# A change to a kernel

A Trainium2 kernel in raw Bass. Each change is traced through the code before it is run; then its result is given, and at the end why.

## The inputs

From the reference program:

~~~python
D_MODEL = 1024
BATCH = 1
SEQ = 1024
DEPTH = 1
N_HEADS_A = 16
N_KV_A = 2
HEAD_DIM_A = 64
GROUP_A = N_HEADS_A // N_KV_A
CMP_BLOCK = 32
CMP_STRIDE = 16
CMP_HIDDEN = 128
SEL_BLOCK = 64
SEL_TOPK = 16
WINDOW = 512
Q_BLOCK = 128
N_HEADS_R = 4
KEY_DIM_R = 128
VAL_DIM_R = 256
RET_CHUNK = 128
D_FF = ((8 * D_MODEL + 767) // 768) * 256
ROPE_THETA = 10000.0
EPS = 1e-6
NEG = -1e30
BIG = 1e9
W_Q_A = N_HEADS_A * HEAD_DIM_A
W_KV_A = 3 * 2 * N_KV_A * HEAD_DIM_A
W_G_A = 3 * N_HEADS_A
W_Q_R = N_HEADS_R * KEY_DIM_R
W_K_R = N_HEADS_R * KEY_DIM_R
W_V_R = N_HEADS_R * VAL_DIM_R
W_G_R = N_HEADS_R * VAL_DIM_R
W_MERGE = 2 * D_MODEL
IN_WIDTHS = (W_Q_A, W_KV_A, W_G_A, W_Q_R, W_K_R, W_V_R, W_G_R, W_MERGE)
IN_SPLITS = tuple(int(v) for v in np.cumsum(IN_WIDTHS)[:-1])
N_IN = sum(IN_WIDTHS)
kernel_name = "nsa_retention_gated_hybrid_block"
_drawn_inputs = setup_inputs
def setup_inputs(seed: int = 0) -> dict:
    key = jax.random.key(seed)
    ks = jax.random.split(key, 20)
    f32 = jnp.float32
    L = DEPTH
    nrm = lambda k, shape, s: jax.random.normal(k, shape, f32) * s
    gain = lambda k: 1.0 + 0.1 * jax.random.normal(k, (L, D_MODEL), f32)
    cmp_in = CMP_BLOCK * HEAD_DIM_A
    return {
        "x": jax.random.normal(ks[0], (BATCH, SEQ, D_MODEL), f32),
        "g_pre_mix": gain(ks[1]),
        "w_in": nrm(ks[2], (L, D_MODEL, N_IN), D_MODEL ** -0.5),
        "cmp_pos_k": nrm(ks[3], (L, CMP_BLOCK, HEAD_DIM_A), 0.1),
        "cmp_w1_k": nrm(ks[4], (L, cmp_in, CMP_HIDDEN), cmp_in ** -0.5),
        "cmp_w2_k": nrm(ks[5], (L, CMP_HIDDEN, HEAD_DIM_A), CMP_HIDDEN ** -0.5),
        "cmp_pos_v": nrm(ks[6], (L, CMP_BLOCK, HEAD_DIM_A), 0.1),
        "cmp_w1_v": nrm(ks[7], (L, cmp_in, CMP_HIDDEN), cmp_in ** -0.5),
        "cmp_w2_v": nrm(ks[8], (L, CMP_HIDDEN, HEAD_DIM_A), CMP_HIDDEN ** -0.5),
        "w_branch_a": nrm(ks[9], (L, N_HEADS_A * HEAD_DIM_A, D_MODEL), (N_HEADS_A * HEAD_DIM_A) ** -0.5),
        "w_branch_b": nrm(ks[10], (L, N_HEADS_R * VAL_DIM_R, D_MODEL), (N_HEADS_R * VAL_DIM_R) ** -0.5),
        "w_out": nrm(ks[11], (L, D_MODEL, D_MODEL), D_MODEL ** -0.5),
        "g_post_mix": gain(ks[12]),
        "g_pre_ffn": gain(ks[13]),
        "w_ffn_gate": nrm(ks[14], (L, D_MODEL, D_FF), D_MODEL ** -0.5),
        "w_ffn_up": nrm(ks[15], (L, D_MODEL, D_FF), D_MODEL ** -0.5),
        "w_ffn_down": nrm(ks[16], (L, D_FF, D_MODEL), D_FF ** -0.5),
        "g_post_ffn": gain(ks[17]),
    }
def setup_inputs(seed=0):
    import zlib
    import numpy as np
    out = dict(_drawn_inputs(seed))
    spreads = {}
    factors = {'cmp_pos_k': 8.0}
    for name, (base, spread) in spreads.items():
        noise = np.random.default_rng([zlib.crc32(name.encode()), seed]).standard_normal(out[name].shape)
        drawn = base * np.exp(spread * noise) if base else spread * noise
        out[name] = __import__('jax').numpy.asarray(drawn.astype(out[name].dtype))
    for name, factor in factors.items():
        out[name] = (out[name] * factor).astype(out[name].dtype)
    return out
~~~

## The kernel

This version passes the check below. Parts that the changes do not touch are left out, as marked.

~~~python
from contextlib import ExitStack
import concourse.bass as bass
from concourse import mybir
F32 = mybir.dt.float32
FR = mybir.dt.float32r
ALU = mybir.AluOpType
ACT = mybir.ActivationFunctionType
AX = mybir.AxisListType
P = 128
S = 1024
D = 1024
KC = D // P
SC = S // P
HALF = 512
DH = 64
KV = 2
NCMP = 64
RH = 4
DV = 256
# ... lines 20 to 23 left out
PAIRS = 8
# ... lines 25 to 27 left out
B_PAIR = B_Q0 + 1
B_WB = B_PAIR + 3 * PAIRS
# ... lines 30 to 33 left out
def groups_of(qi):
    sel = [("sel", kb, kb * P) for kb in range(qi + 1)]
# ... lines 36 to 38 left out
def layer(nc, x_d, wst_d, norm_d, rope_a_d, rope_r_d, ret_d, mask_d, w1_d, pos_d, w2k_d, w2v_d, out_d):
# ... lines 40 to 42 left out
    with ExitStack() as ctx:
        def sem(name):
            return ctx.enter_context(nc.semaphore(name))
        def tile(scope, name, shape, dt=F32):
            return scope.enter_context(nc.sbuf_tensor(name, [P, *shape], dt))
        XH = tile(ctx, "act_hi", [KC, S], FR)
        XL = tile(ctx, "act_lo", [KC, S], FR)
# ... lines 50 to 52 left out
        ident = tile(ctx, "ident", [P])
# ... lines 54 to 58 left out
        ps = ctx.enter_context(nc.psum_tensor("ps", [P, 8, HALF], F32))
# ... lines 60 to 84 left out
        R = tile(scr, "ret_state", [DV])
        Rh = tile(scr, "ret_state_hi", [2, DV], FR)
        Rl = tile(scr, "ret_state_lo", [2, DV], FR)
# ... lines 88 to 92 left out
        rrs = tile(scr, "ret_rstd", [SC])
        scr.close()
        sca = ExitStack()
# ... lines 96 to 102 stand in the diff
        kcl = tile(sca, "cmp_keys_lo", [KV, NCMP], FR)
        vch = tile(sca, "cmp_values_hi", [KV, DH], FR)
        vcl = tile(sca, "cmp_values_lo", [KV, DH], FR)
        gates = tile(sca, "gates", [SC, 48])
        qhi = tile(sca, "q_hi", [S], FR)
        qlo = tile(sca, "q_lo", [S], FR)
        maskr = tile(sca, "masks_r", [2 * P + SC * NCMP], FR)
        identr = tile(sca, "ident_r", [P], FR)
        scf = ExitStack()
        maskf = tile(scf, "masks_f32", [2 * P + SC * NCMP + 1])
        fraw = tile(scf, "kv_raw", [2, S])
        fswp = tile(scf, "kv_swapped", [S])
        kcs = tile(scf, "cmp_in_k", [KV, S + 16])
        vcs = tile(scf, "cmp_in_v", [KV, S + 16])
        w1 = tile(scf, "cmp_w1", [2, 16, P])
        w2k = tile(scf, "cmp_w2_k_twice", [P])
        w2v = tile(scf, "cmp_w2_v", [DH])
        pos = tile(scf, "cmp_pos", [2, 16])
        hb = tile(scf, "cmp_bias", [2])
# ... lines 122 to 143 stand in the diff
        ring2 = tile(scm, "loaded_rows", [2, S])
        mt = tile(scm, "merge_gate", [2, S])
        scm1 = ExitStack()
        YH = tile(scm1, "mix_hi", [KC, S], FR)
        YL = tile(scm1, "mix_lo", [KC, S], FR)
        tmp = tile(scm1, "branch_gated", [S])
        scm1.close()
        xn2 = tile(scm, "x_mid_normed", [2, D])
        sg = tile(scm, "silu_gate", [S])
        ff = tile(scm, "ffn_hidden", [S])
        FH = tile(scm, "ffn_hidden_hi", [2, S], FR)
        FL = tile(scm, "ffn_hidden_lo", [2, S], FR)
# ... lines 156 to 169 left out
        block = ctx.enter_context(nc.Block())
        def matmul3(out, wh_, wl_, xh_, xl_, first, last):
            nc.tensor.matmul(out, wh_, xh_, start=first, stop=False)
            nc.tensor.matmul(out, wh_, xl_, start=False, stop=False)
            return nc.tensor.matmul(out, wl_, xh_, start=False, stop=last)
        def t_job(pe, slot, n, xh, xl, bank, k_ready=None):
            pe.wait_ge(block_split, n)
            for k in range(KC):
# ... lines 178 to 180 left out
                for w, x in ((w_h, xh), (w_h, xl), (w_l, xh)):
                    for half in range(2):
                        mm = nc.tensor.matmul(ps[:, bank + half, :], w, x[:, k, half * HALF:(half + 1) * HALF],
                                              start=(k == 0 and w is w_h and x is xh),
                                              stop=(k == KC - 1 and w is w_l))
            mm.then_inc(blocks_multiplied, 1)
        s1_sq, s1_ms, s1_rms, s1_rstd = sem("s1_sq"), sem("s1_ms"), sem("s1_rms"), sem("s1_rstd")
        s1_xn, s1_tr, s1_hi, s1_lo = sem("s1_xn"), sem("s1_tr"), sem("s1_hi"), sem("s1_lo")
        def norm_T_act(act, hi, tr, hi_sem):
            for t in range(2 * SC):
                s, g = divmod(t, 2)
                act.wait_ge(tr, t + 1)
                nc.scalar.activation(hi[:, 4 * g:4 * g + 4, s * P:(s + 1) * P],
                                     ps[:, t % 4, :].rearrange("p (k n) -> p k n", k=4), ACT.Copy).then_inc(hi_sem, 1)
# ... lines 195 to 204 left out
        def norm_lo(dve, s, hi, lo, hi_sem, lo_sem):
            for g in range(2):
                t = 2 * s + g
                dve.wait_ge(hi_sem, t + 1)
                at = (slice(None), slice(4 * g, 4 * g + 4), slice(s * P, (s + 1) * P))
                nc.vector.tensor_tensor(lo[at], ps[:, t % 4, :].rearrange("p (k n) -> p k n", k=4),
                                        hi[at].bitcast(F32), ALU.subtract).then_inc(lo_sem, 1)
        def norm_T_pe(pe, rows, xn_sem, tr, lo_sem):
            for t in range(2 * SC):
# ... lines 214 to 217 left out
                for k in range(4):
                    mm = nc.tensor.transpose(ps[:, t % 4, k * P:(k + 1) * P],
# ... lines 220 to 373 left out
        def ret_dve(dve):
# ... lines 375 to 377 left out
            with dve.Fori(0, RH) as h:
# ... lines 379 to 440 left out
                for e in range(2):
                    for q in range(2):
                        dve.wait_ge(r_yt, h * 4 + (2 * e + q + 1))
                        at = slice(q * HALF, (q + 1) * HALF)
# ... lines 445 to 447 left out
        a_vcs, a_kcs, a_kk = sem("a_cmp_v_in"), sem("a_cmp_k_in"), sem("a_keys_placed")
        a_pad, a_mask = sem("a_pad"), sem("a_mask")
        a_hi, a_lo, a_vh, a_vl = sem("a_key_hi"), sem("a_key_lo"), sem("a_value_hi"), sem("a_value_lo")
# ... lines 451 to 457 left out
        def fixed_pe(pe):
# ... lines 459 to 463 left out
            for j in range(4):
                pe.wait_ge(block_split, B_KV + 5 + j)
                for k2 in range(2):
                    k = 2 * j + k2
                    for s in range(SC):
                        if k == 0 and s % 2 == 0:
                            pe.wait_ge(a_raw, s // 2 + 1)
                        at = slice(k2 * HALF, k2 * HALF + 304)
                        mm = matmul3(ps[:, bank_of(s), 0:304], XH[:, k, s * P:(s + 1) * P], XL[:, k, s * P:(s + 1) * P],
                                     wh[:, j % 2, at], wl[:, j % 2, at], k == 0, k == KC - 1)
                mm.then_inc(blocks_multiplied, 1)
# ... lines 475 to 478 left out
            for t, (src, ready) in enumerate(((kcs, a_kcs), (vcs, a_vcs))):
                pe.wait_ge(ready, 64)
                for jj in range(16):
                    mm = nc.tensor.matmul(ps[:, 4 + t, 0:P].rearrange("p (v n) -> p v n", v=KV), w1[:, t, jj, :],
                                          src[:, :, 2 * jj:2 * jj + 16 * (NCMP - 1) + 1:16],
                                          start=(jj == 0), stop=(jj == 15))
                mm.then_inc(a_mlp, 1)
                for jj in range(16):
                    mm = nc.tensor.matmul(ps[:, 6, t:t + 1], w1[:, t, jj, :], pos[:, t, jj:jj + 1],
                                          start=(jj == 0), stop=(jj == 15))
                mm.then_inc(a_mlp, 1)
# ... lines 490 to 494 left out
            for v in range(KV):
                mm = nc.tensor.matmul(ps[0:NCMP, 0, v * DH:(v + 1) * DH], hid[:, 1, v * NCMP:(v + 1) * NCMP], w2v[:],
                                      start=True, stop=True)
            mm.then_inc(a_cmp, 1)
# ... lines 499 to 502 left out
        def place_cmp(act, dst, src, done):
            for v in range(KV):
                act.dma_start(dst[0:64, v, 0:S], src[64 * v:64 * v + 64, :]).then_inc(done, 16)
                act.dma_start(dst[64:128, v, 0:S - 1], src[64 * v:64 * v + 64, 1:S]).then_inc(done, 16)
        def place_keys(act, br):
# ... lines 508 to 514 stand in the diff
            act.wait_ge(r_y_stored, 16 * (RH + 1))
            for dst, src in ((acos[:], rope_a_d[0]), (asin[:], rope_a_d[1]), (maskf[:], mask_d),
# ... lines 517 to 519 left out
            nc.scalar.activation(fraw[:, 0, :], two_banks(4), ACT.Copy).then_inc(a_raw, 1)
            act.wait_ge(a_raw, 1)
            swap32(act, fswp, fraw[:, 0, :], a_swp)
            act.wait_ge(blocks_multiplied, B_KV + 2)
            nc.scalar.activation(fraw[:, 1, :], two_banks(6), ACT.Copy).then_inc(a_raw, 1)
# ... lines 525 to 530 left out
            nc.scalar.activation(fraw[:, 0, :], two_banks(0), ACT.Copy).then_inc(a_raw, 1)
            act.wait_ge(a_raw, 3)
            swap32(act, fswp, fraw[:, 0, :], a_swp)
            act.wait_ge(blocks_multiplied, B_KV + 4)
            act.wait_ge(a_vcs, 64)
            nc.scalar.activation(fraw[:, 1, :], two_banks(2), ACT.Copy).then_inc(a_raw, 1)
            act.wait_ge(a_rope, 6)
            nc.scalar.activation(qhi[:], fraw[:, 0, :], ACT.Copy).then_inc(a_hi, 1)
            act.wait_ge(a_raw, 4)
            swap32(act, fswp, fraw[:, 1, :], a_swp)
            act.wait_ge(a_hi, 1)
# ... lines 542 to 548 stand in the diff
            place_keys(act, 1)
            act.wait_ge(blocks_multiplied, B_KV + 8)
            for g, b in ((0, 4), (1, 0)):
                nc.scalar.activation(Vh[:, 4 * g:4 * g + 4, :], ps[:, b:b + 4, 0:256], ACT.Copy).then_inc(a_vh, 1)
            for g, b in ((0, 4), (1, 0)):
                act.wait_ge(a_vl, g + 1)
                nc.scalar.activation(gates[:, 4 * g:4 * g + 4, :], ps[:, b:b + 4, 256:304], ACT.Sigmoid)\
                    .then_inc(a_gate, 1)
            for t in range(2):
                act.wait_ge(a_mlp, 4)
                nc.scalar.activation(hb[:, t:t + 1], ps[:, 6, t:t + 1], ACT.Copy).then_inc(a_hb, 1)
# ... lines 560 to 563 left out
            nc.scalar.activation(kch[:].rearrange("p v n -> p (v n)"), ps[:, 7, 0:P], ACT.Copy).then_inc(a_chi, 1)
# ... lines 565 to 567 left out
        def rope_dve(x, y, count):
            nc.vector.tensor_tensor(x, x, acos[:], ALU.mult).then_inc(a_rope, 1)
            nc.vector.tensor_tensor(y, y, asin[:], ALU.mult).then_inc(a_rope, 1)
            nc.vector.wait_ge(a_rope, count + 2)
            nc.vector.tensor_tensor(x, x, y, ALU.add).then_inc(a_rope, 1)
        def fixed_dve(dve):
# ... lines 574 to 580 left out
            nc.vector.tensor_copy(identr[:], ident[:]).then_inc(a_mask, 1)
            dve.wait_ge(a_swp, 64)
            rope_dve(fraw[:, 0, :], fswp[:], 0)
# ... lines 584 to 600 stand in the diff
                                    kch[:].rearrange("p v n -> p (v n)").bitcast(F32), ALU.subtract).then_inc(a_clo, 1)
            dve.wait_ge(a_chi, 2)
            nc.vector.tensor_tensor(vcl[0:NCMP].rearrange("p v n -> p (v n)"), ps[0:NCMP, 0, 0:P],
                                    vch[0:NCMP].rearrange("p v n -> p (v n)").bitcast(F32), ALU.subtract)\
                .then_inc(a_clo, 1)
            nc.vector.memset(Pw[:, :, 5 * P + NCMP:6 * P], 0.0).then_inc(a_pad, 1)
        UNITS = 2 * SC
        GROUPS = [groups_of(u // 2) for u in range(UNITS)]
        GOFF = [sum(len(g) for g in GROUPS[:u]) for u in range(UNITS + 1)]
# ... lines 610 to 622 stand in the diff
        att_s, att_mx, att_nm, att_exp = sem("att_scores"), sem("att_max"), sem("att_neg_max"), sem("att_exp")
        att_tr, att_hi, att_lo, att_pv = sem("att_turned"), sem("att_pt_hi"), sem("att_pt_lo"), sem("att_pv")
        att_c, att_og, att_y = sem("att_weights"), sem("att_gated_sem"), sem("att_y_rows")
        att_yt, att_yc, y_stored = sem("att_y_turned"), sem("att_y_copied"), sem("y_att_stored")
        def fill_pe(pe, base, done, slot0, m0, m1):
            for m in range(m0, m1):
                blk, half, r = m // 48, m // 24 % 2, m % 24
                k, pas = divmod(r, 3)
                slot = (slot0 + blk) % 2
                if r == 0:
                    if half == 0:
                        pe.wait_ge(block_split, base + (blk + 1))
                    pe.wait_ge(fill_out, done + (2 * blk + half))
                w = (wl if pas == 2 else wh)[:, slot, k * P:(k + 1) * P]
                x = (XL if pas == 1 else XH)[:, k, half * HALF:(half + 1) * HALF]
# ... lines 638 to 647 stand in the diff
                    nc.tensor.matmul(out[:, col:col + w], identr[:], m, start=False, stop=False)
# ... lines 649 to 662 stand in the diff
                a, b = (lo + 4 * g) * P, (lo + min(nb, 4 * g + 4)) * P
# ... lines 664 to 679 stand in the diff
                probs = Ps if kind == "sel" else Pw
# ... lines 681 to 707 stand in the diff
            fixed_pe(pe)
            pe.wait_ge(a_clo, 2)
            pe.wait_ge(block_split, B_Q0 + 1)
            for half in range(2):
                for k in range(KC):
                    if half == 1 and k == 0:
                        pe.wait_ge(fill_out, 1)
                    w_h, w_l = wh[:, 0, k * P:(k + 1) * P], wl[:, 0, k * P:(k + 1) * P]
                    at = slice(half * HALF, (half + 1) * HALF)
# ... lines 717 to 744 stand in the diff
            blk, half = divmod(j, 2)
            at = slice(half * HALF, (half + 1) * HALF)
            if half == 0:
                act.wait_ge(fill_half, n * 3 + (blk + 2))
            else:
                act.wait_ge(blocks_multiplied, n * 3 + (B_PAIR + blk + 1))
            if blk == 0:
# ... lines 752 to 757 stand in the diff
                nc.scalar.activation(fm[:], ps[:, F_BANK, :], ACT.Copy).then_inc(fill_out, 1)
                act.wait_ge(fill_out, n * 6 + (2 * blk + half + 3))
# ... lines 760 to 770 stand in the diff
            else:
                act.wait_ge(att_nm, n * 32 + (2 * u + 2))
# ... lines 773 to 798 stand in the diff
            nc.scalar.sem_inc(y_stored, 16)
            act.wait_ge(a_pad, 7)
            for half in range(2):
# ... lines 802 to 805 left out
                nc.scalar.activation(raw[:, half * HALF:(half + 1) * HALF], ps[:, F_BANK, :], ACT.Copy)\
                    .then_inc(fill_out, 1)
# ... lines 808 to 838 stand in the diff
                nc.vector.reduce_max(mx[:, p, 1:2], two_banks(0)[:, 0:(qi + 1) * P], AX.X).then_inc(att_mx, 1)
                dve.wait_ge(att_mx, n * 48 + (3 * u + 1))
                nc.vector.tensor_scalar(nm[:, p, 1:2], mx[:, p, 1:2], -ATT_SCALE, None, ALU.mult).then_inc(att_nm, 1)
            else:
                w = (min(qi, 4) + 1) * P
                dve.wait_ge(att_s, n * 32 + (2 * u + 2))
                nc.vector.reduce_max(mx[:, p, 2:3], two_banks(2)[:, 0:w], AX.X).then_inc(att_mx, 1)
                nc.vector.reduce_max(mx[:, p, 0:1], ps[:, 3, P:P + NCMP], AX.X).then_inc(att_mx, 1)
# ... lines 847 to 901 stand in the diff
            tt(qhi[:], raw[:], zero[:].to_broadcast([P, S]), ALU.add).then_inc(q_steps, 1)
            pool.wait_ge(q_steps, r * 4 + 4)
# ... lines 904 to 910 stand in the diff
                for kv in range(KV):
                    n = i * 2 + kv
                    for j in range(3):
                        if j == 2:
                            rope_pool(pool, n + 1)
                            pool.wait_ge(q_asm, n * 64 + 64)
                            rope_pool_split(pool, n + 1)
                        b = B_PAIR + 1 + 3 * kv + j
# ... lines 919 to 933 left out
        def merge_job(pe, slot, n, xh, xl, bank, ready):
            pe.wait_ge(block_split, n)
            for k in range(KC):
                pe.wait_ge(m_lo, ready + k + 1)
                w_h, w_l = wh[:, slot, k * P:(k + 1) * P], wl[:, slot, k * P:(k + 1) * P]
                for w, x in ((w_h, xh), (w_h, xl), (w_l, xh)):
                    for half in range(2):
                        mm = nc.tensor.matmul(ps[:, bank + half, :], w, x[:, k, half * HALF:(half + 1) * HALF],
                                              start=(k == 0 and w is w_h and x is xh),
                                              stop=(k == KC - 1 and w is w_l))
            mm.then_inc(blocks_multiplied, 1)
        def merge_act(act):
            act.wait_ge(q_asm, (PAIRS + 1) * 64)
            act.wait_ge(y_stored, (PAIRS + 1) * 16)
            act.wait_ge(m_stored, (4 * PAIRS + 1) * 16)
# ... lines 949 to 952 left out
            def split_y(k):
                act.wait_ge(m_ld[k % 2], 16 * (k // 2 + 1))
                dst = YH if k < KC else XH
                nc.scalar.activation(dst[:, k % KC, :], ring2[:, k % 2, :], ACT.Copy).then_inc(m_hi, 1)
# ... lines 957 to 1071 left out
        def ffn_gate_up_pe(pe, c, b, slot, first=False):
# ... lines 1073 to 1078 left out
        def ffn_down_pe(pe, c, odd, b, slot, first=False):
# ... lines 1080 to 1132 left out
        def ffn_add_dve(dve, c, down_block, t, first=False):
# ... lines 1134 to 1170 left out
        def _(sp):
# ... lines 1172 to 1183 left out
        def _(pool):
            nc.gpsimd.memset(zero[:], 0.0).then_inc(zero_set, 1)
            pool.wait_ge(zero_set, 1)
            def split(slot, b, loads, reused=True):
# ... lines 1188 to 1193 left out
                nc.gpsimd.tensor_tensor(wl[:, slot, :], wraw[:, slot, :], wh[:, slot, :].bitcast(F32),
                                        ALU.subtract).then_inc(block_split, 1)
# ... lines 1196 to 1201 left out
            first = B_WB + 1
# ... lines 1203 to 1207 left out
        def _(pe):
# ... lines 1209 to 1214 left out
        def _(act):
            act.dma_start(ident[:], norm_d[4, :, 0:P]).then_inc(consts_loaded, 16)
# ... lines 1217 to 1223 left out
        def _(dve):
# ... lines 1225 to 1229 left out
def kernel(**inputs):
# ... lines 1231 to 1237 left out
    wq, wkv, wg, wqr, wkr, wvr, wgr, wm = (w_in[:, e - w:e] for e, w in zip(ends, widths))
    def t_blocks(w):
        return list(w.reshape(KC, P, -1, P).transpose(2, 1, 0, 3).reshape(-1, P, 1024))
    def row_blocks(w, n):
        per = 1024 // n
        return list(w.reshape(KC // per, per, P, n).transpose(0, 2, 1, 3).reshape(-1, P, 1024))
# ... lines 1244 to 1250 stand in the diff
    for h in range(RH):
        blocks += row_blocks(wvr[:, h * DV:(h + 1) * DV], DV) + [qr[h], kr[h], gr[2 * h], gr[2 * h + 1]]
    blocks += [kv[0], kv[1], kv[2], kv[4]] + row_blocks(vsg, HALF)
    blocks.append(q[0])
    for n in range(PAIRS):
        blocks += [q[order[min(n + 1, PAIRS - 1)]], m[KC + n], m[n]]
    blocks += t_blocks(a["w_branch_b"][0])
    blocks += t_blocks(a["w_branch_a"][0].reshape(PAIRS, P, D)[order].reshape(D, D))
# ... lines 1259 to 1309 left out
    for name in arrays:
        arrays[name] = np.ascontiguousarray(arrays[name])
        args.append(nc.dram_tensor(name, arrays[name].shape, F32, kind="ExternalInput").ap())
    args.append(nc.dram_tensor("out", (S, D), F32, kind="ExternalOutput").ap())
# ... lines 1314 to 1316 left out
~~~

## The check

Each version is built for the chip and then run in the instruction-level simulator with its race detector on. The run must end, and the outputs must be finite and agree with the reference within bounds. A version can fail by a data race, a semaphore race, a deadlock, NaN or inf, wrong values, a read of memory that it has not written, or a refusal by the build. The simulator fills memory that was never written with NaN and refuses most reads of bytes that still belong to an earlier tile.

## Change 1, to the kernel above

~~~diff
--- before.py
+++ after.py
@@ -96,7 +96,7 @@
         acos = tile(sca, "att_cos", [S])
         asin = tile(sca, "att_sin", [S])
         kk = tile(sca, "keys_hi_twice", [2, KV, S], FR)
-        kl = tile(sca, "keys_lo", [2, KV, S], FR)
+        kl = tile(sca, "keys_lo", [2, S], FR)
         Vh = tile(sca, "values_hi", [SC, 2 * KV * DH], FR)
         Vl = tile(sca, "values_lo", [SC, 2 * KV * DH], FR)
         kch = tile(sca, "cmp_keys_hi", [KV, NCMP], FR)
@@ -122,22 +122,22 @@
         hid = fswp[:, 0:2 * P].rearrange("p (t n) -> p t n", t=2)
         scf.close()
         raw = tile(sca, "q_raw", [S])
-        swp = tile(sca, "q_swapped", [S])
-        qst = tile(sca, "q_hi_over_lo", [2, S], FR)
+        swp = qlo[:].bitcast(F32)
+        qst = tile(sca, "q_hi_over_lo", [2, 2, S], FR)
         Ps = tile(sca, "probs_sel", [2, S])
         Pw = tile(sca, "probs_win_cmp", [2, 6 * P])
-        PTh = tile(sca, "probs_T_hi", [2, HALF], FR)
-        PTl = tile(sca, "probs_T_lo", [2, HALF], FR)
+        PTh = tile(sca, "probs_T_hi", [3, HALF], FR)
+        PTl = tile(sca, "probs_T_lo", [3, HALF], FR)
         fm = tile(sca, "merge_half", [HALF])
         yT = tile(sca, "att_y_T", [S])
         yn = tile(sca, "att_y", [2, P])
-        og = tile(sca, "att_gated", [3, 2, DH])
+        og = tile(sca, "att_gated", [3, DH])
         mx = tile(sca, "row_max", [2, 3])
         nm = tile(sca, "neg_max", [2, 3])
-        ls = tile(sca, "row_sum", [2, 3, 2])
-        lm = tile(sca, "row_sum_held", [6])
-        li = tile(sca, "row_sum_inv", [6])
-        rg = tile(sca, "row_weight", [6])
+        ls = tile(sca, "row_sum", [2, 3])
+        lm = tile(sca, "row_sum_held", [2, 3])
+        li = tile(sca, "row_sum_inv", [2, 3])
+        rg = tile(sca, "row_weight", [2, 3])
         sca.close()
         scm = ExitStack()
         x2 = tile(scm, "x_mid", [SC, D])
@@ -508,7 +508,6 @@
             for v in range(KV):
                 for a in range(2):
                     act.dma_start(kk[64 * a:64 * a + 64, br, v, :].bitcast(F32), qhi[64 * v:64 * v + 64, :].bitcast(F32)).then_inc(a_kk, 16)
-                act.dma_start(kl[0:64, br, v, :].bitcast(F32), qlo[64 * v:64 * v + 64, :].bitcast(F32)).then_inc(a_kk, 16)
         def two_banks(b):
             return ps[:, b:b + 2, :].rearrange("p a n -> p (a n)")
         def fixed_act(act):
@@ -542,7 +541,7 @@
             act.wait_ge(a_lo, 1)
             place_keys(act, 0)
             act.wait_ge(a_rope, 9)
-            act.wait_ge(a_kk, 96)
+            act.wait_ge(a_kk, 64)
             nc.scalar.activation(qhi[:], fraw[:, 1, :], ACT.Copy).then_inc(a_hi, 1)
             act.wait_ge(a_hi, 2)
             act.wait_ge(a_lo, 2)
@@ -584,17 +583,17 @@
             dve.wait_ge(a_swp, 128)
             rope_dve(fraw[:, 0, :], fswp[:], 3)
             dve.wait_ge(a_hi, 1)
-            nc.vector.tensor_tensor(qlo[:], fraw[:, 0, :], qhi[:].bitcast(F32), ALU.subtract).then_inc(a_lo, 1)
+            nc.vector.tensor_tensor(kl[:, 0, :], fraw[:, 0, :], qhi[:].bitcast(F32), ALU.subtract).then_inc(a_lo, 1)
             dve.wait_ge(a_swp, 192)
             rope_dve(fraw[:, 1, :], fswp[:], 6)
             dve.wait_ge(a_hi, 2)
-            nc.vector.tensor_tensor(qlo[:], fraw[:, 1, :], qhi[:].bitcast(F32), ALU.subtract).then_inc(a_lo, 1)
+            nc.vector.tensor_tensor(kl[:, 1, :], fraw[:, 1, :], qhi[:].bitcast(F32), ALU.subtract).then_inc(a_lo, 1)
             for g, b in ((0, 4), (1, 0)):
                 dve.wait_ge(a_vh, g + 1)
                 nc.vector.tensor_tensor(Vl[:, 4 * g:4 * g + 4, :], ps[:, b:b + 4, 0:256],
                                         Vh[:, 4 * g:4 * g + 4, :].bitcast(F32), ALU.subtract).then_inc(a_vl, 1)
             dve.wait_ge(a_gate, 2)
-            first = gates[:, 0, :].rearrange("p (n b h) -> p n b h", b=3, h=2)[:, :, 0, :]
+            first = gates[:, 0, :].rearrange("p (m b) -> p m b", b=3)[:, :, 0]
             nc.vector.tensor_scalar(first, first, maskf[:, VALID:VALID + 1], None, ALU.mult).then_inc(a_gv, 1)
             dve.wait_ge(a_chi, 1)
             nc.vector.tensor_tensor(kcl[:].rearrange("p v n -> p (v n)"), ps[:, 7, 0:P],
@@ -610,13 +609,25 @@
         NG = GOFF[-1]
         FILL = 3 * 48
         BR = {"cmp": 0, "sel": 1, "win": 2}
+        UNIT_OF = [u_ for u_ in range(UNITS) for _ in GROUPS[u_]]
+        WIN0 = [len([g_ for g_ in GROUPS[u_] if g_[0][0] == "sel"]) for u_ in range(UNITS)]
+        assert NG % 2 == 0
+        SHARE = [9 - 1.7 * len(g_) for gs in GROUPS for g_ in gs]
+        FILL_TO, FILL_AT = [], []
+        for s_ in range(NG):
+            last_ = FILL_TO[-1] if s_ else 0
+            want_ = int((FILL - 24) * sum(SHARE[:s_ + 1]) / sum(SHARE) + 0.5)
+            FILL_TO.append(min(want_, (last_ // 24 + 1) * 24))
+            if FILL_TO[-1] % 24 == 0 and FILL_TO[-1] > last_:
+                FILL_AT.append(s_)
+        assert len(FILL_AT) == 5 and FILL_AT[-1] < NG and FILL_TO[-1] == FILL - 24
+        GATED_AT = [GOFF[u_ + 1] + 1 for u_ in range(UNITS)]
+        Y_AT = [GOFF[2 * q_ + 2] + 2 for q_ in range(SC)]
         TURNS = []
-        for u_ in range(UNITS):
-            TURNS += [("g", GOFF[u_] + g_) for g_ in range(len(GROUPS[u_]))]
-            if u_ >= 2 and u_ % 2 == 0:
-                TURNS.append(("y", u_ // 2 - 1))
+        for s_ in range(NG):
+            TURNS += [("g", s_)] + ([("y", Y_AT.index(s_))] if s_ in Y_AT else [])
         TURNS.append(("y", SC - 1))
-        assert NG % 2 == 0 and len(TURNS) % 2 == 0
+        assert len(TURNS) % 2 == 0
         O_BANK, F_BANK, T_BANK = 6, 7, 4
         q_swp, q_steps, q_roped, q_asm = sem("q_swapped"), sem("q_rope_steps"), sem("q_roped"), sem("q_placed")
         fill_half, fill_out, m_stored = sem("fill_half"), sem("fill_out"), sem("merge_logits_stored")
@@ -638,10 +649,11 @@
                 mm = nc.tensor.matmul(ps[:, F_BANK, :], w, x, start=(r == 0), stop=(r == 23))
                 if r == 23:
                     mm.then_inc(blocks_multiplied if half else fill_half, 1)
-        def scores_pe(pe, n, kv, u):
-            qi, h = divmod(u, 2)
-            q2 = qst[:, h, qi * P:(qi + 1) * P]
-            q1 = qst[0:64, h, qi * P:(qi + 1) * P]
+        def scores_pe(pe, n, kv0, u, part):
+            kv, (qi, h) = (kv0 + u // UNITS) % KV, divmod(u % UNITS, 2)
+            q2 = qst[:, kv, h, qi * P:(qi + 1) * P]
+            own = slice(64 * kv, 64 * kv + 64)
+            q1 = qst[own, kv, h, qi * P:(qi + 1) * P]
             def block(out, k_hi, k_lo, masks):
                 nc.tensor.matmul(out, q2, k_hi, start=True, stop=False)
                 for col, w, m in masks:
@@ -649,14 +661,14 @@
                 return nc.tensor.matmul(out, q1, k_lo, start=False, stop=True)
             diag, edge = maskr[:, 0:P], maskr[:, P:2 * P]
             if u >= 1:
-                pe.wait_ge(att_exp, n * 48 + (3 * u - 2))
-            for g in range(qi // 4 + 1):
-                a, b = g * HALF, min((g + 1) * HALF, (qi + 1) * P)
-                mm = block(ps[:, g, 0:b - a], kk[:, 0, kv, a:b], kl[0:64, 0, kv, a:b],
-                           [(qi % 4 * P, P, diag)] if g == qi // 4 else [])
-            mm.then_inc(att_s, 1)
-            if u >= 1:
-                pe.wait_ge(att_exp, n * 48 + 3 * u)
+                pe.wait_ge(att_exp, n * 48 + (3 * u - 2 if part == 0 else 3 * u))
+            if part == 0:
+                for g in range(qi // 4 + 1):
+                    a, b = g * HALF, min((g + 1) * HALF, (qi + 1) * P)
+                    mm = block(ps[:, g, 0:b - a], kk[:, 0, kv, a:b], kl[own, 0, a:b],
+                               [(qi % 4 * P, P, diag)] if g == qi // 4 else [])
+                mm.then_inc(att_s, 1)
+                return
             lo = max(0, qi - 4)
             nb = qi - lo + 1
             for g in range((nb + 3) // 4):
@@ -664,16 +676,17 @@
                 masks = [(0, P, edge)] if qi >= 4 and g == 0 else []
                 if g == (nb - 1) // 4:
                     masks.append(((nb - 1) % 4 * P, P, diag))
-                block(ps[:, 2 + g, 0:b - a], kk[:, 1, kv, a:b], kl[0:64, 1, kv, a:b], masks)
-            block(ps[:, 3, P:P + NCMP], kch[:, kv, :], kcl[0:64, kv, :],
+                block(ps[:, 2 + g, 0:b - a], kk[:, 1, kv, a:b], kl[own, 1, a:b], masks)
+            block(ps[:, 3, P:P + NCMP], kch[:, kv, :], kcl[own, kv, :],
                   [(0, NCMP, maskr[:, CMPM + qi * NCMP:CMPM + (qi + 1) * NCMP])]).then_inc(att_s, 1)
         def bank_free(pe, n, turn):
             if turn >= 2:
                 kind, i = TURNS[turn - 2]
                 pe.wait_ge(att_lo if kind == "g" else att_yc, n * (NG if kind == "g" else SC) + (i + 1))
-        def turn_pe(pe, n, u, g):
-            turn = TURNS.index(("g", GOFF[u] + g))
-            group = GROUPS[u][g]
+        def turn_pe(pe, n, s):
+            u = UNIT_OF[s]
+            group = GROUPS[u][s - GOFF[u]]
+            turn = TURNS.index(("g", s))
             pe.wait_ge(att_exp, n * 48 + (3 * u + (1 if group[0][0] == "sel" else 3)))
             bank_free(pe, n, turn)
             for j, (kind, _, col) in enumerate(group):
@@ -681,27 +694,27 @@
                 mm = nc.tensor.transpose(ps[:, T_BANK + turn % 2, j * P:(j + 1) * P],
                                          probs[:, u % 2, col:col + P], ident[:])
             mm.then_inc(att_tr, 1)
-        def pv_pe(pe, n, kv, u, g):
+        def pv_pe(pe, n, kv, s):
+            u = UNIT_OF[s]
             qi, h = divmod(u, 2)
-            seq = GOFF[u] + g
-            if g == 0 and h == 0 and qi >= 1:
-                pe.wait_ge(att_og, n * SC + qi)
-            pe.wait_ge(att_lo, n * NG + (seq + 1))
+            if s == GOFF[u] and u >= 1:
+                pe.wait_ge(att_og, n * UNITS + u)
+            pe.wait_ge(att_lo, n * NG + (s + 1))
             last_kb = {"sel": qi, "win": qi, "cmp": None}
-            for j, (kind, kb, _) in enumerate(GROUPS[u][g]):
+            for j, (kind, kb, _) in enumerate(GROUPS[u][s - GOFF[u]]):
                 first = kind == "cmp" or kb == (0 if kind == "sel" else max(0, qi - 4))
-                out = ps[:, O_BANK, (BR[kind] * 2 + h) * DH:(BR[kind] * 2 + h + 1) * DH]
+                out = ps[:, O_BANK, (h * 3 + BR[kind]) * DH:(h * 3 + BR[kind] + 1) * DH]
                 if kind == "cmp":
                     v_h, v_l = vch[:, kv, :], vcl[:, kv, :]
                 else:
                     at = slice((BR[kind] - 1) * P + kv * DH, (BR[kind] - 1) * P + (kv + 1) * DH)
                     v_h, v_l = Vh[:, kb, at], Vl[:, kb, at]
-                mm = matmul3(out, PTh[:, seq % 2, j * P:(j + 1) * P], PTl[:, seq % 2, j * P:(j + 1) * P], v_h, v_l,
+                mm = matmul3(out, PTh[:, s % 3, j * P:(j + 1) * P], PTl[:, s % 3, j * P:(j + 1) * P], v_h, v_l,
                              first, kb == last_kb[kind])
             mm.then_inc(att_pv, 1)
         def y_pe(pe, n, qi):
             turn = TURNS.index(("y", qi))
-            pe.wait_ge(att_y, n * SC + (qi + 1))
+            pe.wait_ge(att_y, n * UNITS + (2 * qi + 2))
             bank_free(pe, n, turn)
             nc.tensor.transpose(ps[:, T_BANK + turn % 2, 0:P], yn[:, qi % 2, :], ident[:]).then_inc(att_yt, 1)
         def att_pe(pe):
@@ -717,28 +730,36 @@
                     mm = matmul3(ps[:, F_BANK, :], w_h, w_l, XH[:, k, at], XL[:, k, at], k == 0, k == KC - 1)
                 mm.then_inc(blocks_multiplied if half else fill_half, 1)
             pe.wait_ge(a_mask, 2)
-            pe.wait_ge(a_kk, 192)
+            pe.wait_ge(a_kk, 128)
+            pe.wait_ge(a_lo, 2)
             pe.wait_ge(a_pad, 7)
+            pe.wait_ge(q_asm, 64)
+            for part in range(2):
+                scores_pe(pe, 0, 0, 0, part)
             with pe.Fori(0, PAIRS // 2) as i:
                 for kv in range(KV):
                     n = i * 2 + kv
-                    pe.wait_ge(q_asm, n * 64 + 64)
-                    scores_pe(pe, n, kv, 0)
-                    filled = 0
-                    for u in range(UNITS):
-                        if u + 1 < UNITS:
-                            scores_pe(pe, n, kv, u + 1)
-                        ng = len(GROUPS[u])
-                        turn_pe(pe, n, u, 0)
-                        for g in range(ng):
-                            if g + 1 < ng:
-                                turn_pe(pe, n, u, g + 1)
-                            upto = FILL * (GOFF[u] + g + 1) // NG
-                            fill_pe(pe, n * 3 + B_PAIR, n * 6 + 2, (B_PAIR + 3 * kv) % 2, filled, upto)
-                            filled = upto
-                            pv_pe(pe, n, kv, u, g)
-                        if u >= 2 and u % 2 == 0:
-                            y_pe(pe, n, u // 2 - 1)
+                    def fill(m0, m1):
+                        fill_pe(pe, n * 3 + B_PAIR, n * 6 + 2, (B_PAIR + 3 * kv) % 2, m0, m1)
+                    for s in range(NG):
+                        u = UNIT_OF[s]
+                        g = s - GOFF[u]
+                        turn_pe(pe, n, s)
+                        if g == 0:
+                            if u == UNITS - 1:
+                                pe.wait_ge(q_asm, n * 64 + 128)
+                            scores_pe(pe, n, kv, u + 1, 0)
+                        if g == WIN0[u]:
+                            scores_pe(pe, n, kv, u + 1, 1)
+                        if s >= 2:
+                            pv_pe(pe, n, kv, s - 2)
+                        fill(FILL_TO[s - 1] if s else 0, FILL_TO[s])
+                        if s in Y_AT:
+                            y_pe(pe, n, Y_AT.index(s))
+                    pv_pe(pe, n, kv, NG - 2)
+                    fill(FILL - 24, FILL - 12)
+                    pv_pe(pe, n, kv, NG - 1)
+                    fill(FILL - 12, FILL)
                     y_pe(pe, n, SC - 1)
                     pe.wait_ge(att_yc, n * SC + SC)
         def fill_act(act, n, j):
@@ -752,6 +773,7 @@
                 nc.scalar.activation(raw[:, at], ps[:, F_BANK, :], ACT.Copy).then_inc(fill_out, 1)
                 if half == 1:
                     act.wait_ge(fill_out, n * 6 + 4)
+                    act.wait_ge(q_asm, n * 64 + 64)
                     swap32(act, swp, raw, q_swp)
             else:
                 act.wait_ge(m_stored, n * 64 + 16 * (2 * (blk - 1) + half + 1))
@@ -760,11 +782,11 @@
                 act.dma_start(ml_d[bass.ds(n + (KC if blk == 2 else 0), 1), :, at].rearrange("a p n -> p (a n)"),
                               fm[:]).then_inc(m_stored, 16)
         def exp_act(act, n, u, part):
-            qi, h = divmod(u, 2)
+            qi = u % UNITS // 2
             def exp(kind, out, src):
                 b = BR[kind]
                 nc.scalar.activation(out, src, ACT.Exp, bias=nm[:, u % 2, b:b + 1], scale=ATT_SCALE,
-                                     accum_out=ls[:, qi % 2, b, h:h + 1]).then_inc(att_exp, 1)
+                                     accum_out=ls[:, u % 2, b:b + 1]).then_inc(att_exp, 1)
             if part == 0:
                 act.wait_ge(att_nm, n * 32 + (2 * u + 1))
                 exp("sel", Ps[:, u % 2, 0:(qi + 1) * P], two_banks(0)[:, 0:(qi + 1) * P])
@@ -773,26 +795,24 @@
                 w = (min(qi, 4) + 1) * P
                 exp("win", Pw[:, u % 2, 0:w], two_banks(2)[:, 0:w])
                 exp("cmp", Pw[:, u % 2, 5 * P:5 * P + NCMP], ps[:, 3, P:P + NCMP])
-        def hi_act(act, n, u, g):
-            seq = GOFF[u] + g
-            turn = TURNS.index(("g", seq))
-            w = len(GROUPS[u][g]) * P
-            act.wait_ge(att_tr, n * NG + (seq + 1))
-            if seq >= 2:
-                act.wait_ge(att_pv, n * NG + (seq - 1))
-            nc.scalar.activation(PTh[:, seq % 2, 0:w], ps[:, T_BANK + turn % 2, 0:w], ACT.Copy).then_inc(att_hi, 1)
+        def hi_act(act, n, s):
+            u = UNIT_OF[s]
+            w = len(GROUPS[u][s - GOFF[u]]) * P
+            act.wait_ge(att_tr, n * NG + (s + 1))
+            if s >= 3:
+                act.wait_ge(att_pv, n * NG + (s - 2))
+            nc.scalar.activation(PTh[:, s % 3, 0:w], ps[:, T_BANK + TURNS.index(("g", s)) % 2, 0:w], ACT.Copy).then_inc(att_hi, 1)
         def y_act(act, n, qi):
-            turn = TURNS.index(("y", qi))
             act.wait_ge(att_yt, n * SC + (qi + 1))
             if qi == 0:
                 act.wait_ge(y_stored, n * 16 + 16)
-            nc.scalar.activation(yT[:, qi * P:(qi + 1) * P], ps[:, T_BANK + turn % 2, 0:P], ACT.Copy)\
+            nc.scalar.activation(yT[:, qi * P:(qi + 1) * P], ps[:, T_BANK + TURNS.index(("y", qi)) % 2, 0:P], ACT.Copy)\
                 .then_inc(att_yc, 1)
-        def place_q(act):
+        def place_q(act, turn):
             for h in range(2):
-                act.dma_start(qst[0:64, h, :].bitcast(F32), qhi[64 * h:64 * h + 64, :].bitcast(F32)).then_inc(q_asm, 16)
-                act.dma_start(qst[64:128, h, :].bitcast(F32), qlo[64 * h:64 * h + 64, :].bitcast(F32)).then_inc(q_asm, 16)
-        FILL_AT = [min(s_ for s_ in range(NG) if FILL * (s_ + 1) // NG >= 24 * (j + 1)) for j in range(6)]
+                for a, part in ((64 * turn, qhi), (64 - 64 * turn, qlo)):
+                    act.dma_start(qst[a:a + 64, turn, h, :].bitcast(F32),
+                                  part[64 * h:64 * h + 64, :].bitcast(F32)).then_inc(q_asm, 16)
         def att_act(act):
             fixed_act(act)
             nc.scalar.sem_inc(m_stored, 16)
@@ -808,31 +828,37 @@
             act.wait_ge(fill_out, 2)
             swap32(act, swp, raw, q_swp)
             act.wait_ge(q_roped, 1)
-            place_q(act)
+            place_q(act, 0)
+            for part in range(2):
+                exp_act(act, 0, 0, part)
             with act.Fori(0, PAIRS // 2) as i:
                 for kv in range(KV):
                     n = i * 2 + kv
-                    exp_act(act, n, 0, 0)
-                    exp_act(act, n, 0, 1)
-                    for u in range(UNITS):
-                        for g in range(max(2, len(GROUPS[u]))):
-                            if g < len(GROUPS[u]):
-                                hi_act(act, n, u, g)
-                            if g < 2 and u + 1 < UNITS:
-                                exp_act(act, n, u + 1, g)
-                            for j in range(6):
-                                at = FILL_AT[j] - GOFF[u]
-                                if 0 <= at < len(GROUPS[u]) and g == min(at + 1, len(GROUPS[u]) - 1):
-                                    fill_act(act, n, j)
-                        if u >= 2 and u % 2 == 0:
-                            y_act(act, n, u // 2 - 1)
+                    for s in range(NG):
+                        u = UNIT_OF[s]
+                        g = s - GOFF[u]
+                        if s - 1 in FILL_AT:
+                            fill_act(act, n, FILL_AT.index(s - 1))
+                        if s - 1 in Y_AT:
+                            y_act(act, n, Y_AT.index(s - 1))
+                        hi_act(act, n, s)
+                        if g == 0 and u >= 1 and len(GROUPS[u - 1]) - 1 == WIN0[u - 1]:
+                            exp_act(act, n, u, 1)
+                        if g == 1:
+                            exp_act(act, n, u + 1, 0)
+                        if g > WIN0[u] and g == len(GROUPS[u]) - 1:
+                            exp_act(act, n, u + 1, 1)
+                        if s == GOFF[UNITS - 4]:
+                            act.wait_ge(q_roped, n + 2)
+                            place_q(act, 1 - kv)
+                    if FILL_AT[-1] == NG - 1:
+                        fill_act(act, n, 4)
+                    fill_act(act, n, 5)
                     y_act(act, n, SC - 1)
                     act.wait_ge(att_yc, n * SC + SC)
                     act.dma_start(ya_d[bass.ds(n, 1)].rearrange("a p n -> p (a n)"), yT[:]).then_inc(y_stored, 16)
-                    act.wait_ge(q_roped, n + 2)
-                    place_q(act)
         def max_dve(dve, n, u, part):
-            qi = u // 2
+            qi = u % UNITS // 2
             p = u % 2
             if part == 0:
                 dve.wait_ge(att_s, n * 32 + (2 * u + 1))
@@ -847,55 +873,57 @@
                 dve.wait_ge(att_mx, n * 48 + (3 * u + 3))
                 nc.vector.tensor_scalar(nm[:, p, 0:3:2], mx[:, p, 0:3:2], -ATT_SCALE, None, ALU.mult)\
                     .then_inc(att_nm, 1)
-        def lo_dve(dve, n, u, g):
-            seq = GOFF[u] + g
-            turn = TURNS.index(("g", seq))
-            w = len(GROUPS[u][g]) * P
-            dve.wait_ge(att_hi, n * NG + (seq + 1))
-            nc.vector.tensor_tensor(PTl[:, seq % 2, 0:w], ps[:, T_BANK + turn % 2, 0:w],
-                                    PTh[:, seq % 2, 0:w].bitcast(F32), ALU.subtract).then_inc(att_lo, 1)
-        def combine_dve(dve, n, i, kv, qi):
-            dve.wait_ge(att_pv, n * NG + GOFF[2 * qi + 2])
-            nc.vector.tensor_scalar(lm[:], ls[:, qi % 2].rearrange("p b h -> p (b h)"), 1e-30, None, ALU.max)\
-                .then_inc(att_c, 1)
-            dve.wait_ge(att_c, n * 24 + (3 * qi + 1))
-            nc.vector.reciprocal(li[:], lm[:]).then_inc(att_c, 1)
-            dve.wait_ge(att_c, n * 24 + (3 * qi + 2))
-            nc.vector.tensor_tensor(rg[:], li[:], gates[:, qi, bass.ds(i * 12 + 6 * kv, 6)], ALU.mult)\
-                .then_inc(att_c, 1)
-            dve.wait_ge(att_c, n * 24 + (3 * qi + 3))
-            nc.vector.tensor_tensor(og[:].rearrange("p b h d -> p (b h) d"),
-                                    ps[:, O_BANK, 0:6 * DH].rearrange("p (c d) -> p c d", c=6),
-                                    rg[:].unsqueeze(2).to_broadcast([P, 6, DH]), ALU.mult).then_inc(att_og, 1)
-            dve.wait_ge(att_og, n * SC + (qi + 1))
-            nc.vector.tensor_reduce(yn[:, qi % 2, :], og[:].rearrange("p b h d -> p (h d) b"), AX.X, ALU.add)\
+        def lo_dve(dve, n, s):
+            u = UNIT_OF[s]
+            w = len(GROUPS[u][s - GOFF[u]]) * P
+            dve.wait_ge(att_hi, n * NG + (s + 1))
+            nc.vector.tensor_tensor(PTl[:, s % 3, 0:w], ps[:, T_BANK + TURNS.index(("g", s)) % 2, 0:w],
+                                    PTh[:, s % 3, 0:w].bitcast(F32), ALU.subtract).then_inc(att_lo, 1)
+        def weights_dve(dve, n, i, kv, u):
+            qi, h = divmod(u, 2)
+            dve.wait_ge(att_exp, n * 48 + (3 * u + 3))
+            nc.vector.tensor_scalar(lm[:, u % 2, :], ls[:, u % 2, :], 1e-30, None, ALU.max).then_inc(att_c, 1)
+            dve.wait_ge(att_c, n * 48 + (3 * u + 1))
+            nc.vector.reciprocal(li[:, u % 2, :], lm[:, u % 2, :]).then_inc(att_c, 1)
+            dve.wait_ge(att_c, n * 48 + (3 * u + 2))
+            nc.vector.tensor_tensor(rg[:, u % 2, :], li[:, u % 2, :],
+                                    gates[:, qi, bass.ds(i * 12 + (6 * kv + 3 * h), 3)], ALU.mult).then_inc(att_c, 1)
+        def gated_dve(dve, n, u):
+            qi, h = divmod(u, 2)
+            dve.wait_ge(att_pv, n * NG + GOFF[u + 1])
+            dve.wait_ge(att_c, n * 48 + (3 * u + 3))
+            nc.vector.tensor_tensor(og[:], ps[:, O_BANK, 3 * h * DH:3 * (h + 1) * DH].rearrange("p (c d) -> p c d", c=3),
+                                    rg[:, u % 2, :].unsqueeze(2).to_broadcast([P, 3, DH]), ALU.mult).then_inc(att_og, 1)
+            dve.wait_ge(att_og, n * UNITS + (u + 1))
+            nc.vector.tensor_reduce(yn[:, qi % 2, h * DH:(h + 1) * DH], og[:].rearrange("p b d -> p d b"), AX.X, ALU.add)\
                 .then_inc(att_y, 1)
         def att_dve(dve):
             fixed_dve(dve)
             dve.wait_ge(a_gv, 1)
+            for part in range(2):
+                max_dve(dve, 0, 0, part)
             with dve.Fori(0, PAIRS // 2) as i:
                 for kv in range(KV):
                     n = i * 2 + kv
-                    max_dve(dve, n, 0, 0)
-                    max_dve(dve, n, 0, 1)
-                    for u in range(UNITS):
-                        if u + 1 < UNITS:
+                    for s in range(NG):
+                        u = UNIT_OF[s]
+                        g = s - GOFF[u]
+                        lo_dve(dve, n, s)
+                        if s in GATED_AT:
+                            gated_dve(dve, n, GATED_AT.index(s))
+                        if g == 0:
                             max_dve(dve, n, u + 1, 0)
-                        if u >= 2 and u % 2 == 0:
-                            combine_dve(dve, n, i, kv, u // 2 - 1)
-                        for g in range(max(2, len(GROUPS[u]))):
-                            if g < len(GROUPS[u]):
-                                lo_dve(dve, n, u, g)
-                            if g == 0 and u + 1 < UNITS:
-                                max_dve(dve, n, u + 1, 1)
-                    combine_dve(dve, n, i, kv, SC - 1)
+                        if g == WIN0[u]:
+                            max_dve(dve, n, u + 1, 1)
+                            weights_dve(dve, n, i, kv, u)
+                    gated_dve(dve, n, UNITS - 1)
         def rope_pool(pool, r):
             tt = nc.gpsimd.tensor_tensor
             pool.wait_ge(q_swp, r * 64 + 64)
             tt(raw[:], raw[:], acos[:], ALU.mult).then_inc(q_steps, 1)
-            tt(swp[:], swp[:], asin[:], ALU.mult).then_inc(q_steps, 1)
+            tt(swp, swp, asin[:], ALU.mult).then_inc(q_steps, 1)
             pool.wait_ge(q_steps, r * 4 + 2)
-            tt(raw[:], raw[:], swp[:], ALU.add).then_inc(q_steps, 1)
+            tt(raw[:], raw[:], swp, ALU.add).then_inc(q_steps, 1)
             pool.wait_ge(q_steps, r * 4 + 3)
         def rope_pool_split(pool, r):
             tt = nc.gpsimd.tensor_tensor
@@ -904,7 +932,7 @@
             tt(qlo[:], raw[:], qhi[:].bitcast(F32), ALU.subtract).then_inc(q_roped, 1)
         def att_pool(pool, split):
             pool.wait_ge(att_consts_loaded, 7 * 16)
-            pool.wait_ge(a_kk, 192)
+            pool.wait_ge(a_kk, 128)
             rope_pool(pool, 0)
             rope_pool_split(pool, 0)
             with pool.Fori(0, PAIRS // 2) as i:
@@ -1244,7 +1272,7 @@
     q, kv = t_blocks(wq), t_blocks(wkv)
     qr, kr, gr, m = t_blocks(wqr), t_blocks(wkr), t_blocks(wgr), t_blocks(wm)
     order = [0, 4, 1, 5, 2, 6, 3, 7]
-    gate_w = wg.reshape(D, PAIRS, 2, 3)[:, order].transpose(0, 1, 3, 2).reshape(D, 48)
+    gate_w = wg.reshape(D, PAIRS, 2, 3)[:, order].reshape(D, 48)
     vsg = np.zeros((D, HALF), np.float32)
     vsg[:, 0:P], vsg[:, P:2 * P], vsg[:, 2 * P:2 * P + 48] = wkv[:, 3 * P:4 * P], wkv[:, 5 * P:6 * P], gate_w
     blocks = []
~~~

### Trace

1. Hunks in order.
- `kl` goes from [2,KV,S] to [2,S].
- `swp` becomes a view of `qlo`. `qst` gains a turn dimension, `PTh`/`PTl` get three slots, and `og`, `ls`, `lm`, `li`, `rg` become per unit.
- `place_keys` loses two `kl` DMAs per branch; the `a_kk` waits become 64 and 128.
- `fixed_dve` writes `kl` directly. The gates view changes.
- New or rebuilt tables: UNIT_OF, WIN0, SHARE, FILL_TO, FILL_AT, GATED_AT, Y_AT, TURNS.
- `scores_pe` is split into parts and reaches unit 16. `turn_pe`, `pv_pe`, `y_pe` and the PE loop are rescheduled (banks 0-7).
- `fill_act` gains a `q_asm` wait. `exp_act`, `hi_act`, `y_act`, `place_q` and the ACT loop change.
- DVE gets `weights_dve` and `gated_dve`. Pool uses `swp` without `[:]`. `gate_w` loses its transpose.

2. Keys. `qhi` rows 64v..64v+63 are head v, so `kl[:, 0, :]` holds head v's low part there, and `kl[own, 0, a:b]` reads that head. For turn 1, `place_q` puts `qhi` at a=64 and `qlo` at 0. `q2` spans both against the doubled `kk`, and `q1 = qst[own, kv, h, ...]` is the high part. Both operands start at partition 64, a legal row tile. `kcl` is computed on all partitions of bank 7 from the twice-stored w2k, so `kcl[own, kv, :]` is defined.

3. `a_kk`: two heads by two copies by 16 is 64 per branch, 128 in all. ACT waits 64 before rewriting `qhi`; Pool and PE wait 128. The PE's new read of `kl` is covered by `pe.wait_ge(a_lo, 2)`.

4. Space. `kl` drops 8192 bytes before scf. After scf the new tiles change by: `swp` -4096, `qst` +8192, `PTh`/`PTl` +4096, `og` -768, small rows near zero. The sca total falls slightly. Overlays relative to the scf base: raw 0-4096, qst 4096-20480, Ps to 28672, Pw to 34816, PTh to 40960, PTl to 47104, fm to 49152. The `Pw` memset now touches w1 (32032-48416) as well as vcs. Is w1 still being read? The memset follows `dve.wait_ge(a_chi, 2)`, which follows the last w2v matmuls, and the Trainium skill's TensorE page says matmuls complete in program order. ACT waits `a_pad` 7 before writing `raw`. The early pad writes and scr overlap lie in omitted lines.

5. `swp` over `qlo`: can a swap land while `place_q` still reads `qlo`? Initial placement gives 64, and each n adds 64 at s=GOFF[12]. `act.wait_ge(q_asm, n * 64 + 64)` therefore covers every earlier placement. Pool's `qlo` write comes after `q_steps` r*4+3 and r*4+4, so the add has finished reading `swp`. The `qhi` write waits `q_asm` n*64+64. Nothing else reads `qlo` at these times.

6. Table sizes. Groups are at most four blocks; with `PTh` HALF wide, the unit lengths come to 2,2,2,3,4,4,4,4 per qi (grouping is in omitted lines, inferred). NG=50, GOFF[12]=34. SHARE sums to 198.4. The last group has two blocks, so FILL_TO[48] is int(116.6+0.5)=117 and FILL_TO[49]=120. The cap to the next multiple of 24 forces five entries, with FILL_AT[-1]=49. The assert holds, and `if FILL_AT[-1] == NG - 1` supplies `fill_act(n, 4)`. TURNS has 50+8=58 entries, even.

7. First trip. PE issues both score parts for unit 0, DVE both maxima, ACT both exps. Step s=0: turn 0 needs `att_exp` 1, then scores(1,0) waits 1. Step s=1: turn waits 3, and scores(1,1) waits 3. ACT at s=1 issues exp(1,0), whose maximum DVE issued at s=0. At s=2, ACT issues exp(1,1) because GROUPS[0] ends at WIN0. PE turn s=3 waits `att_exp` 6. No cycle.

8. Middle and last units. For length 4, WIN0=2: scores(u+1,1) at g=2, exp(u+1,0) at g=1, exp(u+1,1) at g=3. At u=15 these give unit 16: counts n*48+49..51 and `att_s` n*32+33,34, exactly next n's unit 0. `divmod(u % UNITS, 2)` gives qi=0, with kv flipped; ACT placed turn 1-kv. The last n runs an unused unit 16, but all its reads are of valid data and both consumers execute.

9. Can the wait `q_asm` n*64+128 deadlock? PE reaches it at s=46. ACT places at s=34 after `q_roped` n+2. Pool ropes after two splits, the second presumably needing the q block finished, which happens when FILL_TO reaches 48, near s=20. Its swap is issued by `fill_act` j=1 just after. None needs ACT beyond s=34. Old readers of `qst[1-kv]` were units 0-15 of n-1, all earlier on PE than the `att_tr` ACT has observed.

10. P·V. `pv_pe(s-2)` at step s waits `att_lo` s-1. `hi_act(s)` waits `att_pv` n*NG+s-2, hence pv(s-3), the last user of slot s%3, issued at step s-1. At n's start slots 0-2 were freed, because ACT's last `y_act` follows `pv_pe(NG-1)`. DVE's `PTl` write is behind `att_hi`.

11. Bank 6. gated(u-1) runs at GOFF[u]+1 after pv(GOFF[u]-1), issued by PE in that same step before anything needing gated. pv(GOFF[u]) at GOFF[u]+2 waits `att_og` n*16+u, so PE write and DVE read never overlap. For next n's unit 0 the final y waited `att_y` n*16+16. A start flag clears bits only, and finished regions keep their data.

12. Banks 4/5. Y_AT[0]=6. The y turn's predecessor by two is g(5). The turn after next waits `att_yc`; `y_act` runs at ACT step 7 before hi(7). y_pe needs gated(1) at DVE step 5. Closed.

13. Row sums. exp(u+2) rewrites `ls[u%2]`; its `att_nm` comes from max(u+2,0), later on DVE than weights(u), whose reciprocal waited `att_c` 3u+1, so the `ls` read had completed. `rg[u%2]` is rewritten two units later, after gated(u). `mx`/`nm` are rewritten only after scores that waited the older exp. `att_c` is 3 per unit, 48 per n. Each reader waits for its producer.

14. Probabilities. `Ps[u%2]` is rewritten after `att_s` of scores(u+2,0), issued after every turn of u. `Pw` likewise through part 1. `yn[qi%2]` is rewritten after pvs issued later than y_pe(qi).

15. Fill. Chunk j waits `fill_out` n*6+2+j; ACT evacuates chunk j-1 at step FILL_AT+1 before hi. Chunk 5 waits chunk 4's evacuation, which ACT issues after the loop, without needing the tail pvs. `fill_act(5)` follows m=143, then y.

16. Gates. `gate_w` is ordered (pair, head, branch). `i*12 + (6*kv + 3*h)` selects three branches, and `[:, :, 0]` is cmp, matching BR. `og` and the bank layout `(h*3+BR)` agree.

17. Merge. `q_asm` ends at 9*64, as `merge_act` waits. The unused exps precede it on ACT.

18. Forecast: no fault found in the printed lines. The riskiest new access is the swap DMA into `qlo`, closed by `act.wait_ge(q_asm, n * 64 + 64)`; the remaining risk is omitted code such as `swap32` and the early writes into shifted tiles. A pass is expected.

Verdict before the run: it passes the check (chance of passing: 84 in 100).

### Result

The version passed the check.

## Why change 1 passed

A near version failed with a data race:

~~~text
PsumBankConflict: PSUM bank conflict (core 0): DVE READ(ps) and the earlier PE WRITE(ps) both use PSUM bank 6, partitions 0-31, and nothing orders them: the earlier instruction is PE instruction #2639 and engine DVE is only synchronized with PE instructions through #2618.
Prior Instruction I-1696 :  PE Matmult out=[dt.float32@ps_set+3264:[[4096, 128], [1, 64]]] in=[dt.float32r@cmp_values_hi_set:[[128, 128], [1, 64]], dt.float32r@probs_T_lo_set+128:[[1536, 128], [1, 128]]] start_tensor_calc=False stop_tensor_calc=True tile_size=(128, 128) tile_position=(0, 0)  update:S[att_pv]++1
[cut]
~~~

From that version to this one (the hunks that bear on the fault; 5 others are left out):

~~~diff
--- before.py
+++ after.py
@@ -622,6 +622,11 @@
                 FILL_AT.append(s_)
         assert len(FILL_AT) == 5 and FILL_AT[-1] < NG and FILL_TO[-1] == FILL - 24
-        GATED_AT = [GOFF[u_ + 1] + 2 for u_ in range(UNITS)]
-        Y_AT = [GOFF[2 * q_ + 2] + 4 for q_ in range(SC)]
+        GATED_AT = [GOFF[u_ + 1] + 1 for u_ in range(UNITS)]
+        Y_AT = [GOFF[2 * q_ + 2] + 2 for q_ in range(SC)]
+        TURNS = []
+        for s_ in range(NG):
+            TURNS += [("g", s_)] + ([("y", Y_AT.index(s_))] if s_ in Y_AT else [])
+        TURNS.append(("y", SC - 1))
+        assert len(TURNS) % 2 == 0
         O_BANK, F_BANK, T_BANK = 6, 7, 4
         q_swp, q_steps, q_roped, q_asm = sem("q_swapped"), sem("q_rope_steps"), sem("q_roped"), sem("q_placed")
@@ -689,6 +698,6 @@
             u = UNIT_OF[s]
             qi, h = divmod(u, 2)
-            if s == GOFF[u] and u >= 2:
-                pe.wait_ge(att_og, n * UNITS + (u - 1))
+            if s == GOFF[u] and u >= 1:
+                pe.wait_ge(att_og, n * UNITS + u)
             pe.wait_ge(att_lo, n * NG + (s + 1))
             last_kb = {"sel": qi, "win": qi, "cmp": None}
@@ -705,8 +714,8 @@
             mm.then_inc(att_pv, 1)
         def y_pe(pe, n, qi):
+            turn = TURNS.index(("y", qi))
             pe.wait_ge(att_y, n * UNITS + (2 * qi + 2))
-            if qi >= 1:
-                pe.wait_ge(att_yc, n * SC + qi)
-            nc.tensor.transpose(ps[:, O_BANK, 6 * DH:8 * DH], yn[:, qi % 2, :], ident[:]).then_inc(att_yt, 1)
+            bank_free(pe, n, turn)
+            nc.tensor.transpose(ps[:, T_BANK + turn % 2, 0:P], yn[:, qi % 2, :], ident[:]).then_inc(att_yt, 1)
         def att_pe(pe):
             fixed_pe(pe)
@@ -899,4 +910,6 @@
                         g = s - GOFF[u]
                         lo_dve(dve, n, s)
+                        if s in GATED_AT:
+                            gated_dve(dve, n, GATED_AT.index(s))
                         if g == 0:
                             max_dve(dve, n, u + 1, 0)
@@ -904,6 +917,4 @@
                             max_dve(dve, n, u + 1, 1)
                             weights_dve(dve, n, i, kv, u)
-                        if s in GATED_AT:
-                            gated_dve(dve, n, GATED_AT.index(s))
                     gated_dve(dve, n, UNITS - 1)
         def rope_pool(pool, r):
~~~

The easiest place to break is PSUM bank 6. `gated_dve` reads one head's columns there while PE is ready to write the other head's. The rule comes from the message and the Trainium skill's PSUM page: two engines may not touch one bank and quadrant together, even at disjoint columns.

The passing version keeps it with `if s == GOFF[u] and u >= 1:` and `pe.wait_ge(att_og, n * UNITS + u)`. Every earlier unit is read before unit u's first write. In the other direction, `gated_dve` waits on `att_pv` up to `GOFF[u + 1]`.

The near version waited only for `n * UNITS + (u - 1)`, from `u >= 2`. That protects the same head's columns two units back, but leaves the previous unit's read open. The write in the message sits at offset 3264, which is 6*512 + 192. That is `(h * 3 + BR[kind]) * DH` with h = 1 and "cmp", so an odd unit's product. The DVE read is likely the `gated_dve` of the even unit before it; the message does not print that instruction. "only synchronized with PE instructions through #2618" falls short of #2639, and that read's own `att_pv` wait covers only its own unit's products.

`y_pe` also wrote bank 6 in the near version. It now uses `T_BANK + turn % 2`, guarded by `bank_free`.

The trace in hindsight. The forecast was right, decided by step 11, which closes bank 6 in both directions with `att_og` n*16+u and the `att_pv` wait. Step 12 covers the moved y transposes.

Step 9 is false in "near s=20". With the grouping of step 6, the shares sum to 73.1 at s=16 and 80.4 at s=17, so FILL_TO is 44 and then 48: s=17. The fill is evacuated at s=18, still well before s=34, so the conclusion stands.

The other numbers recount: 50 groups, 198.4, 117, 58 turns, w1 at 32032-48416.

Step 6 inferred the grouping from left-out lines. Step 4 left the early writes open, and step 9 guessed at the split. The pass settles these for the simulator only; a chip run is not run.

To carry over. When products and their readout are pipelined per head inside one PSUM bank, check that the first write of each unit waits for the previous unit's read, not just for the last reader of the same columns.
